# A change to a kernel

A Trainium2 kernel in Tile. Each change is traced through the code before it is run; then its result is given, and at the end why.

## The inputs

From the reference program:

~~~python
D_MODEL = 1024
BATCH = 1
SEQ = 512
DEPTH = 1
PLE_DIM = 256
D_FF = 4 * D_MODEL
EPS = 1e-6
RET_HEADS = 4
RET_DK = 128
RET_DV = 256
RET_CHUNK = 128
RET_QK = RET_HEADS * RET_DK
RET_V = RET_HEADS * RET_DV
ATT_PATTERNS = ((128, 1), (512, 4), (2048, 16))
N_GROUPS = len(ATT_PATTERNS)
ATT_HEADS = 4
ATT_HD = 128
ATT_W = ATT_HEADS * ATT_HD
ROPE_THETA = 10000.0
N_BRANCH = 2
IN_SIZES = (RET_QK, RET_QK, RET_V, RET_V,
            N_GROUPS * ATT_W, N_GROUPS * ATT_W, N_GROUPS * ATT_W,
            N_BRANCH * D_MODEL)
D_IN = int(sum(IN_SIZES))
IN_OFFSETS = tuple(int(o) for o in np.cumsum(IN_SIZES)[:-1])
kernel_name = "hybrid_gated_retention_dilated_attn_block"
_drawn_inputs = setup_inputs
def setup_inputs(seed: int = 0) -> dict:
    key = jax.random.key(seed)
    ks = jax.random.split(key, 20)
    f32 = jnp.float32
    def nrm(k, shape, scale):
        return jax.random.normal(k, shape, f32) * scale
    def gain(k, shape):
        return 1.0 + 0.02 * jax.random.normal(k, shape, f32)
    return {
        "x": nrm(ks[0], (BATCH, SEQ, D_MODEL), 1.0),
        "p": nrm(ks[1], (DEPTH, BATCH, SEQ, PLE_DIM), 1.0),
        "w_in": nrm(ks[2], (DEPTH, D_MODEL, D_IN), D_MODEL ** -0.5),
        "b_gate": nrm(ks[3], (DEPTH, N_BRANCH * D_MODEL), 0.01),
        "g_mix": gain(ks[4], (DEPTH, D_MODEL)),
        "q_gain": gain(ks[5], (DEPTH, N_GROUPS, ATT_HD)),
        "k_gain": gain(ks[6], (DEPTH, N_GROUPS, ATT_HD)),
        "ret_gn": gain(ks[7], (DEPTH, RET_V)),
        "w_ret_out": nrm(ks[8], (DEPTH, RET_V, D_MODEL), RET_V ** -0.5),
        "w_att_out": nrm(ks[9], (DEPTH, ATT_W, D_MODEL), ATT_W ** -0.5),
        "w_o": nrm(ks[10], (DEPTH, D_MODEL, D_MODEL), D_MODEL ** -0.5),
        "g_mlp": gain(ks[11], (DEPTH, D_MODEL)),
        "w_up": nrm(ks[12], (DEPTH, D_MODEL, D_FF), D_MODEL ** -0.5),
        "w_down": nrm(ks[13], (DEPTH, D_FF, D_MODEL), D_FF ** -0.5),
        "g_ple": gain(ks[14], (DEPTH, D_MODEL)),
        "w_ple_proj": nrm(ks[15], (DEPTH, PLE_DIM, D_MODEL), PLE_DIM ** -0.5),
        "w_ple_gate": nrm(ks[16], (DEPTH, D_MODEL, D_MODEL), D_MODEL ** -0.5),
    }
def setup_inputs(seed=0):
    import zlib
    import numpy as np
    out = dict(_drawn_inputs(seed))
    spreads = {}
    factors = {'b_gate': 28.29,
     'g_mix': 4.202,
     'q_gain': 39.781,
     'k_gain': 39.525,
     'ret_gn': 21.755,
     'g_mlp': 12.223,
     'g_ple': 200.0,
     'p': 8.0,
     'w_ple_proj': 8.0,
     'w_ple_gate': 8.0}
    for name, (base, spread) in spreads.items():
        noise = np.random.default_rng([zlib.crc32(name.encode()), seed]).standard_normal(out[name].shape)
        drawn = base * np.exp(spread * noise) if base else spread * noise
        out[name] = __import__('jax').numpy.asarray(drawn.astype(out[name].dtype))
    for name, factor in factors.items():
        out[name] = (out[name] * factor).astype(out[name].dtype)
    return out
~~~

## The kernel

This version passes the check below.

~~~python
from contextlib import ExitStack
import numpy as np
import concourse.bacc as bacc
import concourse.bass as bass
import concourse.tile as tile
from concourse import mybir
from concourse.bass_utils import run_bass_kernel_spmd
from concourse.masks import make_identity
F32 = mybir.dt.float32
F32R = mybir.dt.float32r
AF = mybir.ActivationFunctionType
ALU = mybir.AluOpType
AX = mybir.AxisListType
P = 128
S = 512
D = 1024
NT = S // P
KD = D // P
DFF = 4 * D
NF = DFF // 512
H = 4
HD = 128
NG = 3
DIL = 4
EPS = 1e-6
SCALE = HD ** -0.5
NEG = -3.0e38
WARM = 12
RQ, RK, RV, RG = 0, 512, 1024, 2048
AQ, AK, AV = 3072, 4608, 6144
GR, GA = 7680, 8704
def shape_constants():
    f = np.float32
    pos = np.arange(S, dtype=f)
    lin = np.arange(64, dtype=f) * f(1 / 63)
    ret = (1 / (10000.0 ** lin.astype(np.float64)).astype(f)).astype(f)
    rope = np.power(10000.0, (-np.arange(0, HD, 2, dtype=f) / f(HD)).astype(np.float64)).astype(f)
    cst = np.zeros((2, S, 2, HD), f)
    for n, fr in enumerate((rope, ret)):
        ang = (pos[:, None] * fr[None]).astype(np.float64)
        c, s = np.cos(ang).astype(f), np.sin(ang).astype(f)
        cst[n, :, 0] = np.concatenate([c, c], 1)
        cst[n, :, 1] = np.concatenate([-s, s], 1)
    i, j = np.arange(P)[:, None], np.arange(P)[None]
    mask = np.full((P, 4 * P), NEG, f)
    mask[:, 0:P][j >= i] = 0.0
    mask[:, P : 2 * P][j <= i] = 0.0
    mask[:, 2 * P : 3 * P][j <= i] = 0.0
    mask[:, 3 * P :][(j <= i) & ((i - j) % 4 == 0)] = 0.0
    log_g = np.log1p(-np.exp2(-5.0 - np.arange(H, dtype=np.float64)))
    d = np.arange(S)[None] - np.arange(P)[:, None]
    dec = np.exp(log_g[:, None, None] * np.maximum(d, 0)[None]) * (HD ** -0.5)
    dec = np.where(d[None] >= 0, dec, 0.0).astype(f)
    return {"c_rot": cst.reshape(2 * S, 2 * HD), "c_mask": mask, "c_dec": dec}
def R(ap):
    return ap.bitcast(F32R)
class Block:
    def __init__(self, ctx, tc, a):
        self.tc, self.nc, self.a = tc, tc.nc, a
        pool = lambda n, b, **k: ctx.enter_context(tc.tile_pool(name=n, bufs=b, **k))
        self.const = pool("const", 1)
        self.wraw = pool("wraw", 3)
        self.wsp = pool("wsp", 4)
        self.bigp = pool("bigp", 16)
        self.tmpp = pool("tmpp", 12)
        self.tabp = pool("tabp", 4)
        self.sm = pool("sm", 8)
        self.psg = pool("psg", 4, space=bass.MemoryType.PSUM)
        self.psa = pool("psa", 4, space=bass.MemoryType.PSUM)
        self.dram = pool("dram", 1, space=bass.MemoryType.DRAM)
        self.n = 0
        self.ev = 0
        self.clock = 0
        self.queue = []
        self.done = set()
        self.plan, self.raws, self.loaded, self.used = [], [], [], 0
    def later(self, lag, fn, key=None):
        self.queue.append((self.clock + lag, fn, key))
    def pop(self, i):
        _, fn, key = self.queue.pop(i)
        fn()
        if key is not None:
            self.done.add(key)
    def tick(self):
        self.clock += 1
        for i, (ready, _, _) in enumerate(self.queue):
            if ready <= self.clock:
                self.pop(i)
                return
    def force(self, key):
        while key not in self.done:
            self.pop(0)
    def nm(self, s):
        self.n += 1
        return f"{s}{self.n}"
    def big(self, s="b"):
        return self.bigp.tile([P, 4, 512], F32, tag="big", name=self.nm(s))
    def tmp(self, s="t"):
        return self.tmpp.tile([P, 512], F32, tag="tmp", name=self.nm(s))
    def small(self, w, s="s"):
        return self.sm.tile([P, w], F32, tag=f"sm{w}", name=self.nm(s))
    def bank(self, s="pa"):
        return self.psa.tile([P, 512], F32, tag="psa", name=self.nm(s))
    def gbank(self, s="pg"):
        return self.psg.tile([P, 512], F32, tag="psg", name=self.nm(s))
    def evac(self, out, in_):
        self.ev ^= 1
        if self.ev:
            self.nc.scalar.activation(out, in_, AF.Copy)
        else:
            self.nc.vector.tensor_copy(out, in_)
    AHEAD = 2
    def plan_rows(self, w, c0, nk, r0=0):
        for u in range(nk // 2):
            self.plan.append((w[r0 + 256 * u : r0 + 256 * (u + 1), c0 : c0 + 512], 2 * u if w is self.w_in else None))
    def plan_cols(self, w, c0, nk):
        for u in range(nk // 4):
            self.plan.append((w[512 * u : 512 * (u + 1), c0 : c0 + 256], 4 * u if w is self.w_in else None))
    def fetch(self, n):
        while len(self.raws) < min(len(self.plan), n):
            src, g0 = self.plan[len(self.raws)]
            raw = self.wraw.tile([P, 1024], F32, tag="raw", name=self.nm("raw"))
            k = src.shape[0] // P
            raw = raw.rearrange("p (k n) -> p k n", k=k)
            self.nc.sync.dma_start(raw, src.rearrange("(k p) n -> p k n", p=P))
            self.raws.append((raw, g0))
    def ahead(self, n):
        while len(self.loaded) < min(len(self.plan), self.used + n):
            self.fetch(len(self.loaded) + 1)
            self.loaded.append(self.split_unit(*self.raws[len(self.loaded)]))
    def units(self, n):
        self.ahead(n + (self.AHEAD if self.used else 0))
        out = self.loaded[self.used : self.used + n]
        self.used += n
        return out
    def split_unit(self, raw, g0):
        nc = self.nc
        k = raw.shape[1]
        hi = self.wsp.tile([P, 1024], F32, tag="whi", name=self.nm("whi")).rearrange("p (k n) -> p k n", k=k)
        lo = self.wsp.tile([P, 1024], F32, tag="wlo", name=self.nm("wlo")).rearrange("p (k n) -> p k n", k=k)
        if g0 is None:
            nc.scalar.activation(R(hi), raw, AF.Copy)
            nc.vector.tensor_tensor(R(lo), raw, hi, op=ALU.subtract)
        else:
            for i in range(k):
                g = self.gcol[:, g0 + i : g0 + i + 1]
                nc.scalar.activation(R(hi[:, i]), raw[:, i], AF.Copy, scale=g)
                nc.vector.scalar_tensor_tensor(R(lo[:, i]), raw[:, i], g, hi[:, i], op0=ALU.mult, op1=ALU.subtract)
        return R(hi), R(lo)
    def mm3(self, ps, sh, sl, mh, ml, first, last):
        t = self.nc.tensor
        t.matmul(ps, sh, mh, start=first, stop=False)
        t.matmul(ps, sh, ml, start=False, stop=False)
        t.matmul(ps, sl, mh, start=False, stop=last)
    def rows_gemm(self, act, nk, consume, perm=False, group=2, need=None, wave=False):
        banks = [None] * NT
        nu = nk // 2
        if wave:
            us = []
            for t, u in sorted(((t, u) for t in range(NT) for u in range(nu)), key=lambda p: (max(p), p)):
                if u == len(us):
                    us += self.units(1)
                need(t)
                if u == 0:
                    banks[t] = self.gbank()
                wh, wl = us[u]
                for k in range(2):
                    kk = 2 * u + k
                    sh, sl = self.stat(act, kk, t, perm)
                    self.mm3(banks[t], sh, sl, wh[:, k], wl[:, k], kk == 0, kk == nk - 1)
                if u == nu - 1:
                    consume(t, banks[t])
            return
        for u0 in range(0, nu, group):
            us = self.units(min(group, nu - u0))
            for t in range(NT):
                if need is not None:
                    need(t)
                if u0 == 0:
                    banks[t] = self.gbank()
                for u, (wh, wl) in enumerate(us):
                    for k in range(2):
                        kk = 2 * (u0 + u) + k
                        sh, sl = self.stat(act, kk, t, perm)
                        self.mm3(banks[t], sh, sl, wh[:, k], wl[:, k], kk == 0, kk == nk - 1)
                    if u0 + u < nu - 1:
                        self.tick()
                if u0 + len(us) == nu:
                    consume(t, banks[t])
                    self.tick()
    def stat(self, act, k, t, perm):
        out = []
        for part in act:
            c = part[k // 4][:, k % 4]
            out.append(R(c.rearrange("p (l r) -> p r l", r=DIL)[:, t] if perm else c[:, t * P : (t + 1) * P]))
        return out
    def cols_gemm(self, act, nk, consume):
        banks = [self.gbank(), self.gbank()]
        nu = nk // 4
        us = self.units(nu)
        for n in range(2):
            for u, (wh, wl) in enumerate(us):
                for k in range(4):
                    kk = 4 * u + k
                    c = slice(n * P, (n + 1) * P)
                    self.mm3(banks[n], wh[:, k, c], wl[:, k, c],
                             R(act[0][kk // 4][:, kk % 4]), R(act[1][kk // 4][:, kk % 4]),
                             kk == 0, kk == nk - 1)
                    if kk == nk - 1:
                        consume(n, banks[n])
                    if k % 2:
                        self.tick()
    def rstd(self, ss, w, count):
        v, r = self.small(w, "v"), self.small(w, "r")
        self.nc.vector.tensor_scalar(v, ss, 1.0 / count, EPS, op0=ALU.mult, op1=ALU.add)
        self.nc.gpsimd.tensor_tensor(r, v, self.mhalf[:, :w], op=ALU.pow)
        return r
    def split_T(self, src, t, gcol, c, dst):
        nc = self.nc
        for part in src:
            n = part.shape[1] // P
            ps = self.bank("pt")
            for k in range(n):
                nc.tensor.transpose(ps[:, k * P : (k + 1) * P], part[:, k * P : (k + 1) * P], self.ident)
            for k in range(n):
                if gcol is None:
                    break
                i, o = ps[:, k * P : (k + 1) * P], slice(t * P, (t + 1) * P)
                kk = c + k
                g = gcol(kk)
                hi, lo = dst[0][kk // 4][:, kk % 4, o], dst[1][kk // 4][:, kk % 4, o]
                nc.scalar.activation(R(hi), i, AF.Copy, scale=g)
                nc.vector.scalar_tensor_tensor(R(lo), i, g, hi, op0=ALU.mult, op1=ALU.subtract)
            if gcol is None:
                pv = ps.rearrange("p (k t) -> p k t", k=4)
                hi, lo = (d[c // 4][:, :, t * P : (t + 1) * P] for d in dst)
                nc.scalar.activation(R(hi), pv, AF.Copy)
                nc.vector.tensor_tensor(R(lo), pv, hi, op=ALU.subtract)
            c += n
    def norm_T(self, x, t, goff, dst, key, lag):
        nc = self.nc
        ss = self.small(2, "ss")
        for h in range(2):
            j = self.tmp("j")
            nc.scalar.activation(j, x[:, h * 512 : (h + 1) * 512], AF.Square, accum_out=ss[:, h : h + 1])
        s1 = self.small(1, "s1")
        nc.vector.tensor_tensor(s1, ss[:, 0:1], ss[:, 1:2], op=ALU.add)
        r = self.rstd(s1, 1, D)
        for h in range(2):
            y = self.tmp("y")
            nc.vector.tensor_scalar(y, x[:, h * 512 : (h + 1) * 512], r, None, op0=ALU.mult)
            gain = None if goff is None else lambda k: self.gcol[:, goff + k : goff + k + 1]
            self.later(lag, lambda y=y, h=h: self.split_T([y], t, gain, 4 * h, dst), (key, t, h))
    def new_act(self, nbig, s):
        return ([self.big(s + "h") for _ in range(nbig)], [self.big(s + "l") for _ in range(nbig)])
    def setup(self):
        nc, a = self.nc, self.a
        rows = self.const.tile([48, P], F32, name="rows")
        names = ("g_mix", "ret_gn", "g_mlp", "g_ple", "b_gate")
        def row_loads(ns):
            for n in ns:
                o, k = 8 * names.index(n), a[n].shape[1] // P
                nc.sync.dma_start(rows[o : o + k], a[n][0].rearrange("(k p) -> k p", p=P))
        row_loads(names[:1])
        self.x_tiles = []
        xb = [self.big("x") for _ in range(2)]
        for t in range(NT):
            v = xb[t // 2].rearrange("p (t c) n -> p t (c n)", t=2)[:, t % 2]
            for h in range(2):
                c = slice(h * 512, (h + 1) * 512)
                nc.sync.dma_start(v[:, c], a["x"][0, t * P : (t + 1) * P, c])
            self.fetch(min(t + 1, 3))
            self.x_tiles.append(v)
        self.ident = self.const.tile([P, P], F32, name="ident")
        make_identity(nc, self.ident)
        warm = self.tmp("warm")
        nc.vector.memset(warm, 0.0)
        wb, wps = warm.bitcast(mybir.dt.bfloat16), self.bank("warm")
        for _ in range(WARM):
            nc.tensor.matmul(wps, wb[:, :P], wb[:, :512], start=True, stop=True)
        self.mhalf = self.const.tile([P, H], F32, name="mhalf")
        nc.gpsimd.memset(self.mhalf, -0.5)
        self.gcol = self.const.tile([P, 48], F32, name="gcol")
        def turn(lo, hi):
            ps = self.bank()
            nc.tensor.transpose(ps[:, lo:hi], rows[lo:hi], self.ident[lo:hi, lo:hi])
            nc.vector.tensor_copy(self.gcol[:, lo:hi], ps[:, lo:hi])
        turn(0, 8)
        row_loads(names[1:])
        self.later(20, lambda: turn(0, 48))
        self.rot_c = self.big("rotc")
        rc = self.rot_c.rearrange("p (s u) (v e) -> p s (u v) e", s=2, v=2)
        for s in range(2):
            nc.sync.dma_start(rc[:, s], a["c_rot"][s * S : (s + 1) * S].rearrange("(t p) e -> p t e", p=P))
        self.rc = rc
        mg = self.big("mg")
        self.mask = mg[:, 0]
        nc.sync.dma_start(self.mask, a["c_mask"])
        gv = mg.rearrange("p a b -> p (a b)")[:, 512:].rearrange("p (n w) -> p n w", n=4)
        for n, name in enumerate(("q_gain", "k_gain")):
            g = a[name][0]
            nc.sync.dma_start(gv[:, 2 * n], bass.AP(tensor=g.tensor, offset=g.offset, ap=[[0, P], [1, NG * HD]]))
            for half in range(2):
                nc.sync.dma_start(
                    gv[:, 2 * n + 1].rearrange("p (g e) -> p g e", g=NG)[:, :, half * 64 : half * 64 + 64],
                    bass.AP(tensor=g.tensor, offset=g.offset + 64 * (1 - half), ap=[[0, P], [HD, NG], [1, 64]]))
        self.gains = gv
    def rotate(self, zn, C, Sn):
        nc = self.nc
        t1, t2, o = self.tmp("ro"), self.tmp("ro"), self.tmp("ro")
        v4 = lambda ap: ap.rearrange("p (h e) -> p h e", h=H)
        bc = lambda ap, w: ap.unsqueeze(1).to_broadcast([P, H, w])
        nc.gpsimd.tensor_tensor(v4(t1), v4(zn), bc(C, HD), op=ALU.mult)
        for half in range(2):
            o0, i0 = half * 64, 64 - half * 64
            nc.vector.tensor_tensor(v4(t2)[:, :, o0 : o0 + 64], v4(zn)[:, :, i0 : i0 + 64],
                                    bc(Sn[:, o0 : o0 + 64], 64), op=ALU.mult)
        nc.vector.tensor_tensor(o, t1, t2, op=ALU.add)
        return o
    def heads_T(self, rots, perm, lag):
        out = self.big("hT")
        def head(h):
            ps = self.bank("ph")
            for t in range(NT):
                self.nc.tensor.transpose(ps[:, t * P : (t + 1) * P], rots[t][:, h * HD : (h + 1) * HD], self.ident)
            if perm:
                self.evac(out[:, h].rearrange("p (r l) -> p r l", r=DIL), ps.rearrange("p (l r) -> p r l", r=DIL))
            else:
                self.evac(out[:, h], ps)
        for h in range(H):
            self.later(lag, lambda h=h: head(h))
        return out
    def tables(self, g, n):
        C = self.tabp.tile([P, NT, HD], F32, tag="tab", name=self.nm("C"))
        Sn = self.tabp.tile([P, NT, HD], F32, tag="tab", name=self.nm("S"))
        for o, part, gi in ((C, 0, 2 * n), (Sn, 1, 2 * n + 1)):
            self.nc.gpsimd.tensor_tensor(
                o, self.rc[:, 0, :, part * HD : (part + 1) * HD],
                self.gains[:, gi, g * HD : (g + 1) * HD].unsqueeze(1).to_broadcast([P, NT, HD]), op=ALU.mult)
        return C, Sn
    def att_proj(self, g, n, **kw):
        nc = self.nc
        C, Sn = self.tables(g, n)
        rots = []
        def consume(t, ps):
            ss = self.small(H, "ss")
            j = self.tmp("j")
            for h in range(H):
                c = slice(h * HD, (h + 1) * HD)
                nc.scalar.activation(j[:, c], ps[:, c], AF.Square, accum_out=ss[:, h : h + 1])
            r = self.rstd(ss, H, HD)
            zn = self.tmp("zn")
            nc.vector.tensor_tensor(zn.rearrange("p (h e) -> p h e", h=H), ps.rearrange("p (h e) -> p h e", h=H),
                                    r.unsqueeze(2).to_broadcast([P, H, HD]), op=ALU.mult)
            rots.append(self.rotate(zn, C[:, t], Sn[:, t]))
        self.rows_gemm(self.hT, KD, consume, **kw)
        return self.heads_T(rots, g > 0, 8)
    def v_proj(self, perm):
        v = self.big("v")
        self.rows_gemm(self.hT, KD, lambda t, ps: self.evac(v[:, t], ps), perm=perm)
        return v
    def softmax(self, sc, w, nh, mask, m, l):
        nc = self.nc
        s, e = self.tmp("sm"), self.tmp("se")
        sv = s[:, : nh * w].rearrange("p (h e) -> p h e", h=nh)
        nc.vector.tensor_tensor(sv, sc[:, : nh * w].rearrange("p (h e) -> p h e", h=nh),
                                mask.unsqueeze(1).to_broadcast([P, nh, w]), op=ALU.add)
        nc.vector.tensor_reduce(m, sv, axis=AX.X, op=ALU.max)
        nb = self.small(nh, "nb")
        nc.vector.tensor_scalar(nb, m, -SCALE, None, op0=ALU.mult)
        for h in range(nh):
            c = slice(h * w, (h + 1) * w)
            nc.scalar.activation(e[:, c], s[:, c], AF.Exp, bias=nb[:, h : h + 1], scale=SCALE,
                                 accum_out=l[:, h : h + 1])
        return e
    def transpose4(self, e):
        ps = self.bank("pe")
        for k in range(4):
            self.nc.tensor.transpose(ps[:, k * P : (k + 1) * P], e[:, k * P : (k + 1) * P], self.ident)
        pT = self.tmp("pT")
        self.evac(pT, ps)
        return pT
    def attention(self, g, **kw):
        nc = self.nc
        qT = self.att_proj(g, 0, **kw)
        kT = self.att_proj(g, 1)
        v = self.v_proj(g > 0)
        oT = self.big("oT")
        st = self.const.tile([P, NT, 2, H], F32, name=f"st{g}")
        def scores(r):
            m, l = st[:, r, 0], st[:, r, 1]
            rs = slice(r * P, (r + 1) * P)
            es, pTs = [], []
            wide = g == 0 and r > 0
            if not wide:
                sc = self.bank("sc")
                for h in range(H):
                    nc.tensor.matmul(sc[:, h * P : (h + 1) * P], qT[:, h, rs], kT[:, h, rs], start=True, stop=True)
                es.append(self.softmax(sc, P, H, self.mask[:, 128 * (g + 1) : 128 * (g + 2)], m, l))
            else:
                for hp in range(2):
                    sc = self.bank("sc")
                    for h in range(2):
                        nc.tensor.matmul(sc[:, h * 256 : (h + 1) * 256], qT[:, 2 * hp + h, rs],
                                         kT[:, 2 * hp + h, (r - 1) * P : (r + 1) * P], start=True, stop=True)
                    hs = slice(2 * hp, 2 * hp + 2)
                    es.append(self.softmax(sc, 256, 2, self.mask[:, 0:256], m[:, hs], l[:, hs]))
            for e in es:
                self.later(6, lambda e=e: pTs.append(self.transpose4(e)))
            self.later(10, lambda: values(r, wide, pTs), ("att", g, r))
        def values(r, wide, pTs):
            po = self.bank("po")
            for h in range(H):
                if wide:
                    blocks = [(r - 1 + b, pTs[h // 2][:, (2 * (h % 2) + b) * P : (2 * (h % 2) + b + 1) * P])
                              for b in range(2)]
                else:
                    blocks = [(r, pTs[0][:, h * P : (h + 1) * P])]
                for b, (vt, pt) in enumerate(blocks):
                    nc.tensor.matmul(po[:, h * P : (h + 1) * P], v[:, vt, h * HD : (h + 1) * HD], pt,
                                     start=b == 0, stop=b == len(blocks) - 1)
            pv = po.rearrange("p (h i) -> p h i", h=H)
            if g > 0:
                self.evac(oT[:, :, r * P : (r + 1) * P], pv)
            else:
                ov = oT.rearrange("p h (q a l) -> p h q a l", q=DIL, a=NT)
                self.evac(ov[:, :, :, r], pv.rearrange("p h (l q) -> p h q l", q=DIL))
        for r in range(NT):
            self.later(2, lambda r=r: scores(r))
        return oT, st
    def to_strided(self, st):
        nc = self.nc
        d = self.dram.tile([S, 2 * H], F32, name="st_dram")
        nc.sync.dma_start(d.rearrange("(a u) c -> u a c", u=P), st.rearrange("p a k h -> p a (k h)"))
        out = self.const.tile([P, NT, 2, H], F32, name="st0p")
        nc.sync.dma_start(out.rearrange("p r k h -> p (r k h)"), d.rearrange("(l r) c -> l (r c)", r=DIL))
        return out
    def merge(self, groups, oh, ol):
        nc = self.nc
        groups[0] = (groups[0][0], self.to_strided(groups[0][1]))
        t3 = lambda s: self.sm.tile([P, NT, H], F32, tag="sm16", name=self.nm(s))
        M, den = t3("M"), None
        ms = [st[:, :, 0] for _, st in groups]
        ls = [st[:, :, 1] for _, st in groups]
        nc.vector.tensor_tensor(M, ms[0], ms[1], op=ALU.max)
        M2 = t3("M")
        nc.vector.tensor_tensor(M2, M, ms[2], op=ALU.max)
        es = []
        for g in range(NG):
            d, e, w = t3("d"), t3("e"), t3("w")
            nc.vector.tensor_tensor(d, ms[g], M2, op=ALU.subtract)
            nc.scalar.activation(e, d, AF.Exp, scale=SCALE)
            nc.vector.tensor_tensor(w, e, ls[g], op=ALU.mult)
            es.append(e)
            if den is None:
                den = w
            else:
                n = t3("n")
                nc.vector.tensor_tensor(n, den, w, op=ALU.add)
                den = n
        inv = t3("inv")
        nc.vector.reciprocal(inv, den)
        cs = []
        for g in range(NG):
            c = t3("c")
            nc.vector.tensor_tensor(c, es[g], inv, op=ALU.mult)
            cs.append(c)
        accs = [None] * H
        nat = lambda ap: ap.rearrange("p (l r) -> p r l", r=DIL)
        def weigh(h, g):
            self.force(("att", g, NT - 1))
            ps = self.bank("pc")
            for r in range(DIL):
                nc.tensor.transpose(ps[:, r * P : (r + 1) * P],
                                    cs[g][:, r, h : h + 1].to_broadcast([P, P]), self.ident)
            t = self.tmp("mt")
            nc.vector.tensor_tensor(t, groups[g][0][:, h], ps, op=ALU.mult)
            if g == 0:
                accs[h] = t
                return
            n = self.tmp("mt")
            nc.gpsimd.tensor_tensor(n, accs[h], t, op=ALU.add)
            accs[h] = n
            if g == NG - 1:
                av = n.rearrange("p (r l) -> p r l", r=DIL)
                nc.scalar.activation(R(nat(oh[:, h])), av, AF.Copy)
                nc.vector.tensor_tensor(R(nat(ol[:, h])), av, nat(oh[:, h]), op=ALU.subtract)
        for h in range(H):
            for g in range(NG):
                self.later(8, lambda h=h, g=g: weigh(h, g), ("O", h, g))
    def ret_proj(self):
        rots = []
        def consume(t, ps):
            z = self.tmp("rz")
            self.nc.scalar.activation(z, ps, AF.Copy)
            rots.append(self.rotate(z, self.rc[:, 1, t, :HD], self.rc[:, 1, t, HD:]))
        self.rows_gemm(self.hT, KD, consume)
        return self.heads_T(rots, False, 7)
    def retention(self):
        nc = self.nc
        dec = self.big("dec")
        nc.sync.dma_start(dec, self.a["c_dec"].rearrange("h p c -> p h c"))
        qT = self.ret_proj()
        kT = self.ret_proj()
        A = ([], [])
        for pr in range(2):
            v = self.v_proj(False)
            G = self.big("G")
            def consume(t, ps):
                s = self.tmp("sg")
                nc.scalar.activation(s, ps, AF.Sigmoid)
                nc.vector.tensor_tensor(G[:, t], s, ps, op=ALU.mult)
            self.rows_gemm(self.hT, KD, consume)
            for part in A:
                part.append(self.big("A"))
            for hh in range(2):
                self.ret_head(2 * pr + hh, qT, kT, v, G, dec, A)
        return A
    def ret_head(self, h, qT, kT, v, G, dec, A):
        nc = self.nc
        c = slice((h % 2) * 256, (h % 2) * 256 + 256)
        sT = []
        def scores(j):
            w = S - j * P
            sc = self.bank("rs")
            nc.tensor.matmul(sc[:, :w], kT[:, h, j * P : (j + 1) * P], qT[:, h, j * P :], start=True, stop=True)
            t = self.tmp("rsT")
            nc.vector.tensor_tensor(t[:, :w], sc[:, :w], dec[:, h, :w], op=ALU.mult)
            sT.append(t)
        def values(i):
            y = self.bank("ry")[:, :256]
            ss = self.small(1, "ss")
            for j in range(i + 1):
                nc.tensor.matmul(y, sT[j][:, (i - j) * P : (i - j + 1) * P], v[:, j, c], start=j == 0, stop=j == i)
            At = self.tmp("At")
            nc.scalar.activation(At[:, 256:], y, AF.Square, accum_out=ss)
            r = self.rstd(ss, 1, 256)
            nc.vector.scalar_tensor_tensor(At[:, :256], y, r, G[:, i, c], op0=ALU.mult, op1=ALU.mult)
            self.later(3, lambda: self.split_T([At[:, :256]], i, lambda k: self.gcol[:, 8 + k : 9 + k], 2 * h, A),
                       ("A", h, i))
        for j in range(NT):
            self.later(0, lambda j=j: scores(j))
        for i in range(NT):
            self.later(2, lambda i=i: values(i))
    def mix(self, A, O):
        nc = self.nc
        mx = self.new_act(2, "m")
        for c in range(0, 4, 2):
            parts = {}
            for br, act, nk, bo in (("a", O, H, 40), ("r", A, KD, 32)):
                for cc in (c, c + 1):
                    sg = []
                    def gate(n, ps):
                        s = self.tmp("gs")
                        b = bo + 2 * cc + n
                        nc.scalar.activation(s, ps, AF.Sigmoid, bias=self.gcol[:, b : b + 1])
                        sg.append(s)
                    def branch(n, ps):
                        t = self.tmp("gt")
                        nc.vector.tensor_tensor(t, sg[n], ps, op=ALU.mult)
                        kk = 2 * cc + n
                        if br == "a":
                            parts[kk] = t
                            return
                        m = self.tmp("gm")
                        nc.gpsimd.tensor_tensor(m, t, parts[kk], op=ALU.add)
                        hi, lo = mx[0][kk // 4][:, kk % 4], mx[1][kk // 4][:, kk % 4]
                        nc.scalar.activation(R(hi), m, AF.Copy)
                        nc.vector.tensor_tensor(R(lo), m, hi, op=ALU.subtract)
                    self.cols_gemm(self.hT, KD, gate)
                    for h in range(H):
                        if br == "a":
                            self.force(("O", h, NG - 1))
                        else:
                            for i in range(NT):
                                self.force(("A", h, i))
                    self.cols_gemm(act, nk, branch)
        return mx
    def plan_mix(self):
        for c in range(0, 4, 2):
            for gate, w, nk in ((GA, self.a["w_att_out"][0], H), (GR, self.a["w_ret_out"][0], KD)):
                for cc in (c, c + 1):
                    self.plan_cols(self.w_in, gate + 256 * cc, KD)
                    self.plan_cols(w, 256 * cc, nk)
    def tail(self, mx):
        nc, a = self.nc, self.a
        xb = [self.big("x1") for _ in range(2)]
        xs = [xb[t // 2].rearrange("p (t c) n -> p t (c n)", t=2)[:, t % 2] for t in range(NT)]
        for t in range(NT):
            nc.sync.dma_start(xs[t], a["x"][0, t * P : (t + 1) * P])
        def add(half):
            def f(t, ps):
                v = xs[t][:, half * 512 : (half + 1) * 512]
                nc.vector.tensor_tensor(v, v, ps, op=ALU.add)
            return f
        pT = self.big("pT")
        for t in range(NT):
            pt = self.tmp("p")
            nc.sync.dma_start(pt[:, :256], a["p"][0, 0, t * P : (t + 1) * P])
            def turn(t=t, pt=pt):
                ps = self.bank("pp")
                for k in range(2):
                    nc.tensor.transpose(ps[:, k * P : (k + 1) * P], pt[:, k * P : (k + 1) * P], self.ident)
                hi, lo = pT[:, 0:2, t * P : (t + 1) * P], pT[:, 2:4, t * P : (t + 1) * P]
                pv = ps[:, :256].rearrange("p (k t) -> p k t", k=2)
                nc.scalar.activation(R(hi), pv, AF.Copy)
                nc.vector.tensor_tensor(R(lo), pv, hi, op=ALU.subtract)
            self.later(4, turn, ("p", t))
        self.rows_gemm(mx, KD, add(0))
        h2 = self.new_act(2, "h2")
        def last(t, ps):
            add(1)(t, ps)
            self.norm_T(xs[t], t, 16, h2, "h2", 4)
        self.rows_gemm(mx, KD, last)
        pp = [self.big("pp") for _ in range(2)]
        for half in range(2):
            self.rows_gemm(([pT[:, 0:2]], [pT[:, 2:4]]), 2, lambda t, ps: self.evac(pp[half][:, t], ps),
                           need=lambda t: self.force(("p", t)))
        for t in range(NT):
            for h in range(2):
                self.force(("h2", t, h))
        h3 = None
        us = {}
        for f in range(NF + 1):
            if f < NF:
                u = self.new_act(1, "u")
                us[f] = u
                for c in range(2):
                    def act(n, ps):
                        r, q = self.tmp("ur"), self.tmp("uq")
                        nc.scalar.activation(r, ps, AF.Relu)
                        nc.gpsimd.tensor_tensor(q, r, r, op=ALU.mult)
                        hi, lo = u[0][0][:, 2 * c + n], u[1][0][:, 2 * c + n]
                        nc.scalar.activation(R(hi), q, AF.Copy)
                        nc.vector.tensor_tensor(R(lo), q, hi, op=ALU.subtract)
                    self.cols_gemm(h2, KD, act)
            if f > 0:
                ub = us.pop(f - 1)
                for half in range(2):
                    cons = add(half)
                    if f == NF and half == 1:
                        h3 = self.new_act(2, "h3")
                        def cons(t, ps):
                            add(1)(t, ps)
                            self.norm_T(xs[t], t, 24, h3, "h3", 3)
                    self.rows_gemm(ub, 4, cons)
        out = self.a["out"][0]
        for half in range(2):
            def fin(t, ps):
                for q in range(2):
                    i = slice(q * 256, (q + 1) * 256)
                    c = slice(half * 512 + q * 256, half * 512 + (q + 1) * 256)
                    s, o = self.tmp("fs"), self.tmp("fo")
                    nc.scalar.activation(s[:, i], ps[:, i], AF.Sigmoid)
                    nc.vector.tensor_tensor(o[:, i], s[:, i], pp[half][:, t, i], op=ALU.mult)
                    nc.vector.tensor_tensor(s[:, i], o[:, i], xs[t][:, c], op=ALU.add)
                    nc.sync.dma_start(out[t * P : (t + 1) * P, c], s[:, i])
            self.rows_gemm(h3, KD, fin, need=lambda t: self.force(("h3", t, 1)), group=(4, 2)[half])
    def make_plan(self):
        a, w = self.a, self.w_in
        for g in range(NG):
            for c in (AQ, AK, AV):
                self.plan_rows(w, c + 512 * g, KD)
        for c in (RQ, RK, RV, RG, RV + 512, RG + 512):
            self.plan_rows(w, c, KD)
        self.plan_mix()
        for half in range(2):
            self.plan_rows(a["w_o"][0], 512 * half, KD)
        for half in range(2):
            self.plan_rows(a["w_ple_proj"][0], 512 * half, 2)
        for f in range(NF + 1):
            if f < NF:
                for c in range(2):
                    self.plan_cols(a["w_up"][0], 512 * f + 256 * c, KD)
            if f > 0:
                for half in range(2):
                    self.plan_rows(a["w_down"][0], 512 * half, 4, 512 * (f - 1))
        for half in range(2):
            self.plan_rows(a["w_ple_gate"][0], 512 * half, KD)
    def run(self):
        self.w_in = self.a["w_in"][0]
        self.make_plan()
        self.setup()
        self.hT = self.new_act(2, "h")
        normed = []
        def need(t):
            while len(normed) < min(t + 2, NT):
                n = len(normed)
                self.norm_T(self.x_tiles[n], n, None, self.hT, "h", 0)
                normed.append(n)
            with self.tc.high_priority():
                self.force(("h", t, 1))
        groups = [self.attention(g, **({"need": need, "wave": True} if g == 0 else {})) for g in range(NG)]
        oh, ol = self.big("oh"), self.big("ol")
        self.later(12, lambda: self.merge(groups, oh, ol))
        A = self.retention()
        mx = self.mix(A, ([oh], [ol]))
        self.tail(mx)
        assert self.used == len(self.plan) and not self.queue
_INS = ["x", "p", "w_in", "b_gate", "g_mix", "q_gain", "k_gain", "ret_gn", "w_ret_out", "w_att_out", "w_o",
        "g_mlp", "w_up", "w_down", "g_ple", "w_ple_proj", "w_ple_gate"]
def kernel(**inputs):
    nc = bacc.Bacc("TRN2", target_bir_lowering=False, num_devices=1)
    data = {n: np.ascontiguousarray(inputs[n]) for n in _INS}
    data.update(shape_constants())
    arrays, aps = {}, {}
    for n, v in data.items():
        arrays[f"in_{n}"] = v
        aps[n] = nc.dram_tensor(f"in_{n}", v.shape, mybir.dt.from_np(v.dtype), kind="ExternalInput").ap()
    aps["out"] = nc.dram_tensor("out_0", (1, S, D), F32, kind="ExternalOutput").ap()
    with tile.TileContext(nc) as tc:
        with ExitStack() as ctx:
            Block(ctx, tc, aps).run()
    r = run_bass_kernel_spmd(nc, [arrays], core_ids=[0])
    return r.results[0]["out_0"]
~~~

## The check

Each version is built for the chip and then run in the instruction-level simulator with its race detector on. The run must end, and the outputs must be finite and agree with the reference within bounds. A version can fail by a data race, a semaphore race, a deadlock, NaN or inf, wrong values, a read of memory that it has not written, or a refusal by the build. The simulator fills memory that was never written with NaN and refuses most reads of bytes that still belong to an earlier tile. Tile gives a tile its slot at its first write; tiles of one tag take their slots in the order in which the code first writes them, while other ready work may be reordered; a deadlock over slots is found when the kernel is built.

## Change 1, to the kernel above

~~~diff
--- before.py
+++ after.py
@@ -152,15 +152,12 @@
         t.matmul(ps, sh, mh, start=first, stop=False)
         t.matmul(ps, sh, ml, start=False, stop=False)
         t.matmul(ps, sl, mh, start=False, stop=last)
-    def rows_gemm(self, act, nk, consume, perm=False, group=2, need=None, wave=False):
+    def rows_gemm(self, act, nk, consume, perm=False, group=2, need=None, wave=None):
         banks = [None] * NT
         nu = nk // 2
-        if wave:
+        if wave is not None:
             us = []
-            for t, u in sorted(((t, u) for t in range(NT) for u in range(nu)), key=lambda p: (max(p), p)):
-                if u == len(us):
-                    us += self.units(1)
-                need(t)
+            def part(t, u):
                 if u == 0:
                     banks[t] = self.gbank()
                 wh, wl = us[u]
@@ -170,6 +167,22 @@
                     self.mm3(banks[t], sh, sl, wh[:, k], wl[:, k], kk == 0, kk == nk - 1)
                 if u == nu - 1:
                     consume(t, banks[t])
+            for m in range(NT):
+                with ExitStack() as st:
+                    st.enter_context(self.tc.manual_schedule(engines={mybir.EngineType.Activation,mybir.EngineType.DVE,mybir.EngineType.PE}))
+                    wave(m)
+                    us += self.units(1)
+                    if m < NT - 1:
+                        for t in range(m):
+                            part(t, m)
+                    self.force(("h", m, 1))
+                    if m < NT - 1:
+                        for u in range(m + 1):
+                            part(m, u)
+            for t in range(NT - 1):
+                part(t, NT - 1)
+            for u in range(nu):
+                part(NT - 1, u)
             return
         for u0 in range(0, nu, group):
             us = self.units(min(group, nu - u0))
@@ -287,7 +300,7 @@
             nc.vector.tensor_copy(self.gcol[:, lo:hi], ps[:, lo:hi])
         turn(0, 8)
         row_loads(names[1:])
-        self.later(20, lambda: turn(0, 48))
+        self.turn_rows = lambda: turn(0, 48)
         self.rot_c = self.big("rotc")
         rc = self.rot_c.rearrange("p (s u) (v e) -> p s (u v) e", s=2, v=2)
         for s in range(2):
@@ -383,6 +396,8 @@
     def attention(self, g, **kw):
         nc = self.nc
         qT = self.att_proj(g, 0, **kw)
+        if g == 0:
+            self.later(4, self.turn_rows)
         kT = self.att_proj(g, 1)
         v = self.v_proj(g > 0)
         oT = self.big("oT")
@@ -682,15 +697,8 @@
         self.make_plan()
         self.setup()
         self.hT = self.new_act(2, "h")
-        normed = []
-        def need(t):
-            while len(normed) < min(t + 2, NT):
-                n = len(normed)
-                self.norm_T(self.x_tiles[n], n, None, self.hT, "h", 0)
-                normed.append(n)
-            with self.tc.high_priority():
-                self.force(("h", t, 1))
-        groups = [self.attention(g, **({"need": need, "wave": True} if g == 0 else {})) for g in range(NG)]
+        norm = lambda t: self.norm_T(self.x_tiles[t], t, None, self.hT, "h", 0)
+        groups = [self.attention(g, **({"wave": norm} if g == 0 else {})) for g in range(NG)]
         oh, ol = self.big("oh"), self.big("ol")
         self.later(12, lambda: self.merge(groups, oh, ol))
         A = self.retention()
~~~

### Trace

1. Hunks in order.
   - `rows_gemm`: `wave` becomes a callable. The sorted (t, u) walk becomes an inner `part(t, u)` plus a loop over `m`, each pass inside `tc.manual_schedule(engines={Activation, DVE, PE})`. It touches the four `psg` banks, `raw` (3 slots), `whi`/`wlo` (4 slots each), `tmp`, `psa` and `hT`.
   - `setup`: the `turn(0, 48)` job is no longer queued; it is stored as `self.turn_rows`.
   - `attention`: for `g == 0`, `turn_rows` is queued with lag 4 after the first projection.
   - `run`: `need` and `high_priority` go; `norm` is passed as `wave`.

2. Does the new walk cover every (t, u) once, with u rising for each bank? NT = 4, nk = 8, nu = 4.
   - m=0: no `part(t, 0)` from the first loop, then (0,0).
   - m=1: (0,1), then (1,0), (1,1).
   - m=2: (0,2), (1,2), then (2,0), (2,1), (2,2).
   - m=3: neither inner loop runs, since `m < NT - 1` is false. After the blocks come (0,3), (1,3), (2,3), then (3,0) to (3,3).
   
   That is 16 parts. Each bank begins with kk=0, `start=True`, and ends with kk=7, `stop=True`. Each bank holds a single group over its full 512 columns, so no `first_mm` clears another group's bits. `consume` runs for t = 0, 1, 2, 3, which is the order `rots` needs. The arithmetic is sound.

3. Is each `hT` column block written before its matmuls? `wave(m)` queues ("h", m, 0) and ("h", m, 1) with lag 0. The queue is empty at m=0 because the `turn` job left it. `self.force(("h", m, 1))` pops both before `part(m, ...)`. For m=3 the force comes inside the block and the parts after it. `force` never meets an empty queue. Data dependencies are intact.

4. Is `gcol` written before use? `turn(0, 8)` stays in `setup`, and the nine w_in projections of attention read only columns 0:8 through `g0`. `turn_rows` is queued at clock c+4 behind four head jobs at c+8. `tick` pops the first ready entry, so it runs during the `kT` projection of group 0. Columns 8 and up are first read in `ret_head`, far later. The rewrite of columns 0:8 stores the same transposed values, and Tile orders it against readers. `rows` is loaded by `row_loads(names[1:])` in `setup`. This one is fine.

5. Which weight units are split at which pass? `units(1)` calls `self.ahead(n + (self.AHEAD if self.used else 0))`, with AHEAD = 2.
   - m=0: used=0, `ahead(1)`, loaded reaches 1; unit 0 is split. used becomes 1.
   - m=1: `ahead(3)`, target 1+3 = 4; units 1, 2, 3 are split. used becomes 2.
   - m=2: `ahead(3)`, target 2+3 = 5; unit 4 is split. used becomes 3.
   - m=3: target 6; unit 5 is split.
   
   The raw side: unit 3 takes the `raw` slot of unit 0, whose readers are the two instructions of split 0 in pass 0. Unit 4 takes that of unit 1, read in pass 1. No trouble there.

6. Are there split slots for unit 4? `self.wsp = pool("wsp", 4)`, with tags `whi` and `wlo`, four slots each. Units 0 to 3 fill all four by pass 1. The first write of unit 4's `whi` is `nc.scalar.activation(R(hi[:, i]), raw[:, i], AF.Copy, scale=g)`. It needs one of units 0 to 3 to be released, meaning all of that unit's matmuls finished. Unit 0 is read by (0,0), (1,0), (2,0), (3,0). Every other unit is also read by the row t=3. So no slot can be freed until a (3, u) part has run, and those parts are written after the last block.

7. Can row 3 get ahead of split 4? Pass 2 emits on ScalarE, in order:
   - two `AF.Square` of `norm_T(2)`;
   - the `whi` write of unit 4;
   - the `split_T` activations of t=2, from `self.force(("h", m, 1))`.
   
   Part (2,0) reads `hT` hi at t=2, written by those last activations. If the block holds ScalarE to written order, the t=2 activations stand behind the write of unit 4, which waits for unit 0's release. That release needs (2,0), which needs those activations. The cycle closes inside the single block m=2, without any assumption on order between blocks. Row 3 adds a second loop: `norm_T(3)` and its `split_T` come later still.

8. Could the old walk meet the same wait? Its unit 4 was split at (0,2), also before row 3. However, nothing pinned ScalarE, so the scheduler could leave that write waiting for its slot while norm squares and `split_T` work, raised by `high_priority`, went ahead. The changed text replaces exactly that freedom with `manual_schedule` over ScalarE, VectorE and TensorE. The body of `manual_schedule` is not printed. Its name and its engine set indicate that those engines keep the written order; if it were only a preference, the cycle would vanish.

9. Could the wait be dodged by VectorE or DMA? The fourth and fifth raw loads are on the sync queue and arrive freely. `wlo` of unit 4 waits for the same parts, so VectorE would be stopped likewise, with `scalar_tensor_tensor` of `split_T` behind it. Nothing outside the pinned engines frees a `whi` slot.

10. Other pools. Each pass takes two `j` and two `y` from 12 `tmp` slots. `pt` takes two of four `psa` banks, each freed by the ScalarE and VectorE reads that follow. The `consume` calls fall after the blocks, so they add nothing inside. `psg` needs four banks for t = 0 to 3, which exist. SBUF is unchanged. No new operand form appears, and no GpSimd instruction touches PSUM.

11. Weighing. Values, coverage and `gcol` timing hold. The one fault is the prefetch of a fifth unit into four split slots, placed in a pinned order ahead of the work that would free one. It would be met when the build allocates slots. The remaining doubt is what `manual_schedule` actually enforces. The forecast is a slot deadlock found at build.

Verdict before the run: it deadlocks (chance of passing: 12 in 100).

### Result

The version deadlocked.

~~~text
DeadlockException: Deadlock detected!
Tile C187_901 (needed by I-903, InstTensorTensor from kernel.py::350) is waiting for a slot of tag 'tab' of pool 'tabp' (bufs=4); all of that tag's slots are held by C109_498, C15_147, S110_499, S16_148.
Tile whi57_286 (needed by I-288, InstActivation from kernel.py::147) is waiting for a slot of tag 'whi' of pool 'wsp' (bufs=4); all of that tag's slots are held by whi25_168, whi38_213, whi40_219, whi43_227.
Tile raw114_510 (needed by I-511, InstDMACopy from kernel.py::125) is waiting for a slot of tag 'raw' of pool 'wraw' (bufs=3); all of that tag's slots are held by raw111_502, raw56_284, raw70_355.
Tile pa119_544 (needed by I-545, InstMatmult from kernel.py::299) is waiting for a slot of tag 'psa' of pool 'psa' (bufs=4); all of that tag's slots are held by pt59_304, pt60_311, pt73_363, pt74_370.
If the tiles on a line above must be live at the same time, raise bufs= for their tag or give some of them another tag.
  line 719, in kernel: with tile.TileContext(nc) as tc:
~~~

## Trying a fix

Step 6 found it: `whi57_286` at I-288 is unit 4's `whi`, and the four holders `whi25_168`, `whi38_213`, `whi40_219` and `whi43_227` are units 0 to 3. The wave must split only the unit that its pass reads, since `AHEAD` reaches past four slots.

~~~diff
--- before.py
+++ after.py
@@ -172,5 +172,7 @@
                     st.enter_context(self.tc.manual_schedule(engines={mybir.EngineType.Activation,mybir.EngineType.DVE,mybir.EngineType.PE}))
                     wave(m)
-                    us += self.units(1)
+                    self.ahead(1)
+                    us.append(self.loaded[self.used])
+                    self.used += 1
                     if m < NT - 1:
                         for t in range(m):
~~~

Pass m now splits unit m alone, so the four blocks fill exactly four `whi` and four `wlo` slots and wait for none. Units 4 to 7 are split by the next projection's `units(2)`, written after every wave matmul. The `psa`, `raw` and `tab` waits should clear with the first. The remaining risk is another ordering inside `manual_schedule`, whose body is not printed; coverage and values are unchanged. Chance of passing: 87 in 100.

The patched version passed the check.

The run confirms that splitting one unit per pass removes the deadlock, and that the other three waits went with it. It does not show the result on a chip, where the patched version was not run. The patch cures the fault and keeps the pinning, but gives up split prefetch inside the wave. "must split only the unit that its pass reads" is too strong: capping the prefetch at units 0 to 3 also fits four slots.

## Why change 1 failed

The rule comes from the code and the message: inside one `manual_schedule` block, a write waiting for a slot holds back later work of its listed engine. If the release of every one of that tag's slots needs that work, the block cannot end. The original kernel also split unit 4 before row 3, but pinned nothing, so the `split_T` copies could overtake the waiting write.

On a chip. The build stops while the instructions are being ordered, so no program exists and nothing reaches a chip.

The trace in hindsight. The forecast was right. Steps 6 and 7 decided it. Step 9 is false in "with `scalar_tensor_tensor` of `split_T` behind it": here `goff` is None, so `split_T` uses `nc.vector.tensor_tensor`. Step 8 is false in "norm squares and `split_T` work, raised by `high_priority`": only the `force` call stood inside it, while `norm_T` was called outside. Step 5 is false in "the two instructions of split 0": a `w_in` row unit has k = 2 and a `g0`, so the loop in `split_unit` emits four readers of `raw`, two on ScalarE and two on VectorE. All of them stand in pass 0, so its conclusion holds.

Step 8 guessed the effect of `manual_schedule`, whose body is not printed. The deadlock bears out that it enforces order inside a block. The slots held by `pt73` and `pt74`, likely of row 3, suggest that a later block was not held behind an earlier one. The patched version keeps the pinning and passes, so the pinned order does no harm once the write of unit 4 is out of the blocks.

To carry over. When engines are pinned to written order around a prefetch, count the live tiles of its tag at each pass. Then check that no write needing one slot more stands, on a pinned engine, ahead of the work that would release a slot.
